# A change to a kernel

A Trainium2 kernel in Tile. Each change is traced through the code before it is run; then its result is given, and at the end why.

## The inputs

From the reference program:

~~~python
D_MODEL = 2048
BATCH = 1
SEQ = 256
DEPTH = 2
HEAD_DIM = 128
ATTN_WIDTH = D_MODEL // 2
N_Q_HEADS = ATTN_WIDTH // HEAD_DIM
N_KV_HEADS = N_Q_HEADS // 4
KV_WIDTH = N_KV_HEADS * HEAD_DIM
CONV_WIDTH = D_MODEL // 4
CONV_KERNEL = 31
SGU_WIDTH = D_MODEL // 4
SGU_HEAD_DIM = 128
SGU_HEADS = SGU_WIDTH // SGU_HEAD_DIM
CHUNK = 128
MIX_WIDTH = ATTN_WIDTH + CONV_WIDTH + SGU_WIDTH
IN_WIDTH = ATTN_WIDTH + 2 * KV_WIDTH + 2 * CONV_WIDTH + 2 * SGU_WIDTH
WINDOW = 128
BLOCK = 128
ROPE_THETA = 500000.0
ROT_DIM = HEAD_DIM // 4
D_FF = ((8 * D_MODEL // 3 + 255) // 256) * 256
EPS = 1e-6
kernel_name = "hybrid_parallel_groups_encoder"
_first_inputs = setup_inputs
_narrow_inputs = setup_inputs
~~~

The reference program's inputs, by name, type and shape:

~~~text
x: float32 [1, 256, 2048]
mix_norm_g: float32 [2, 2048]
w_in: float32 [2, 2048, 3584]
sink: float32 [2, 8]
conv_dw_w: float32 [2, 31, 512]
conv_dw_b: float32 [2, 512]
conv_ln_g: float32 [2, 512]
conv_ln_b: float32 [2, 512]
sgu_ln_g: float32 [2, 512]
sgu_ln_b: float32 [2, 512]
sgu_w: float32 [2, 4, 128, 128]
sgu_b: float32 [2, 4, 128]
w_out: float32 [2, 2048, 2048]
ffn_norm_g: float32 [2, 2048]
w_gate: float32 [2, 2048, 5632]
w_up: float32 [2, 2048, 5632]
w_down: float32 [2, 5632, 2048]
final_norm_g: float32 [2048]
~~~

## The kernel

This version passes the check below.

~~~python
import math
from collections import deque
from contextlib import ExitStack
import numpy as np
import concourse.bass as bass
import concourse.tile as tile
from concourse import mybir
from concourse._compat import with_exitstack
F32 = mybir.dt.float32
F32R = mybir.dt.float32r
AF = mybir.ActivationFunctionType
ALU = mybir.AluOpType
AX = mybir.AxisListType
PSUM = bass.MemoryType.PSUM
P = 128
D = 2048
S = 256
DEPTH = 2
KT = D // P
NQ, NKV = 8, 2
FF = 5632
FT = FF // P
TAPS = 31
HALO = TAPS // 2
EPS = 1e-6
NEG = -3.0e38
SCALE = 1.0 / math.sqrt(128.0)
CH = 2048
HC = CH // 2
OFF_Q, OFF_K, OFF_V, OFF_CA, OFF_CG, OFF_U, OFF_VS = 0, 1024, 1280, 1536, 2048, 2560, 3072
MIX_ORDER = [0, 1, 2, 3, 4, 5, 6, 7, 12, 13, 14, 15, 8, 9, 10, 11]
THIRDS = [(0, 16), (16, 16), (32, 12)]
C_G1, C_G2, C_GF = 0, 32, 64
C_L = 80
L_W, L_B, L_CG, L_CB, L_SINK, L_N = 0, 124, 128, 132, 136, 144
C_N = C_L + DEPTH * L_N
T_ID, T_MASK, T_COS, T_SIN, T_N = 0, 128, 640, 896, 1152
class Weights:
    AHEAD = 3
    def __init__(self, nc, w, raw_pool, split_pool):
        self.nc, self.w = nc, w
        self.n = w.shape[0]
        self.raw_pool, self.split_pool = raw_pool, split_pool
        self.raw, self.parts = {}, {}
        self.loaded = self.split_done = 0
        self.cur, self.off = -1, HC
    def load(self, pieces=1):
        i = self.loaded
        if i >= self.n:
            return
        t = self.raw_pool.tile([P, CH], F32, tag="raw", name=f"raw{i}")
        for k in range(pieces):
            c = slice(k * CH // pieces, (k + 1) * CH // pieces)
            self.nc.sync.dma_start(t[:, c], self.w[i, :, c])
        self.raw[i] = t
        self.loaded += 1
    def split(self, pieces=1):
        i = self.split_done
        if i >= 2 * self.n:
            return
        r = self.raw[i // 2][:, i % 2 * HC:(i % 2 + 1) * HC]
        h = self.split_pool.tile([P, HC], F32R, tag="wh", name=f"wh{i}")
        lo = self.split_pool.tile([P, HC], F32R, tag="wl", name=f"wl{i}")
        for k in range(pieces):
            c = slice(k * HC // pieces, (k + 1) * HC // pieces)
            self.nc.scalar.copy(out=h[:, c], in_=r[:, c])
            self.nc.vector.tensor_tensor(
                out=lo[:, c], in0=r[:, c], in1=h[:, c].bitcast(F32), op=ALU.subtract
            )
        self.parts[i] = (h, lo)
        self.split_done += 1
        if i % 2 == 1:
            self.raw.pop(i // 2)
            self.load()
    def take(self, n):
        if self.off == HC:
            self.parts.pop(self.cur, None)
            self.cur += 1
            self.off = 0
            while self.split_done <= min(self.cur + self.AHEAD, 2 * self.n - 1):
                self.split()
        h, lo = self.parts[self.cur]
        c = slice(self.off, self.off + n)
        self.off += n
        return h[:, c], lo[:, c]
class Side:
    def __init__(self):
        self.active = []
    def add(self, gen):
        self.active.append([0, gen])
    def tick(self):
        keep = []
        for item in self.active:
            if item[0] > 0:
                item[0] -= 1
                keep.append(item)
                continue
            try:
                n = next(item[1])
                item[0] = (n or 1) - 1
                keep.append(item)
            except StopIteration:
                pass
        self.active = keep
    def drain(self):
        while self.active:
            self.tick()
@with_exitstack
def encoder_kernel(
    ctx: ExitStack,
    tc: tile.TileContext,
    xT: bass.AP,
    w: bass.AP,
    cst: bass.AP,
    lrow: bass.AP,
    tab: bass.AP,
    out: bass.AP,
):
    nc = tc.nc
    consts = ctx.enter_context(tc.tile_pool(name="consts", bufs=1))
    acts = ctx.enter_context(tc.tile_pool(name="acts", bufs=1))
    raw_pool = ctx.enter_context(tc.tile_pool(name="raw", bufs=3))
    split_pool = ctx.enter_context(tc.tile_pool(name="split", bufs=4))
    tmp = ctx.enter_context(tc.tile_pool(name="tmp", bufs=2))
    ps = ctx.enter_context(tc.tile_pool(name="ps", bufs=5, space=PSUM))
    pm = ctx.enter_context(tc.tile_pool(name="pm", bufs=3, space=PSUM))
    W = Weights(nc, w, raw_pool, split_pool)
    side = Side()
    cs = consts.tile([P, C_N], F32, name="cs")
    tb = consts.tile([P, T_N], F32, name="tb")
    ones = consts.tile([P, P], F32, name="ones")
    eps = consts.tile([P, 1], F32, name="eps")
    mhalf = consts.tile([P, 2], F32, name="mhalf")
    zero = consts.tile([P, 1], F32, name="zero")
    nc.vector.memset(ones, 1.0)
    nc.vector.memset(eps, EPS)
    nc.vector.memset(mhalf, -0.5)
    nc.vector.memset(zero, 0.0)
    ident = tb[:, T_ID:T_ID + P]
    x = [acts.tile([P, S], F32, name=f"x{k}") for k in range(KT)]
    xs = [acts.tile([P, 2 * S], F32R, name=f"xs{k}") for k in range(KT)]
    hm = [acts.tile([P, 2, 2 * S], F32R, name=f"hm{k}") for k in range(KT // 2)]
    nc.sync.dma_start(cs, cst)
    nc.sync.dma_start(x[0], xT[:, 0, :])
    nc.sync.dma_start(x[1], xT[:, 1, :])
    W.load(pieces=4)
    for k in range(2, KT):
        nc.sync.dma_start(x[k], xT[:, k, :])
        if k in (5, 11):
            W.load()
    nc.sync.dma_start(tb, tab)
    def lcol(l, c, n=1):
        o = C_L + l * L_N + c
        return cs[:, o:o + n]
    def hm_part(i, part):
        return hm[i // 2][:, i % 2, part * S:(part + 1) * S]
    def hilo(dst_hi, dst_lo, src):
        nc.scalar.copy(out=dst_hi, in_=src)
        nc.vector.tensor_tensor(
            out=dst_lo, in0=src, in1=dst_hi.bitcast(F32), op=ALU.subtract
        )
    class Sums:
        def __init__(self, name):
            self.acc = tmp.tile([P, S], F32, tag="sqacc", name=f"sqacc_{name}")
            self.n = 0
        def add(self, k):
            if self.n == 0:
                nc.scalar.activation(self.acc, x[k], AF.Square)
            else:
                q = tmp.tile([P, S], F32, tag="sq", name="sq")
                nc.scalar.activation(q, x[k], AF.Square)
                nc.vector.tensor_tensor(out=self.acc, in0=self.acc, in1=q, op=ALU.add)
            self.n += 1
    def feed(k, gcol, sums):
        g = cs[:, gcol + k:gcol + k + 1]
        nc.scalar.activation(xs[k][:, :S], x[k], AF.Copy, scale=g)
        nc.vector.scalar_tensor_tensor(
            out=xs[k][:, S:], in0=x[k], scalar=g, in1=xs[k][:, :S].bitcast(F32),
            op0=ALU.mult, op1=ALU.subtract,
        )
        sums.add(k)
    def rstd_col(sq, n, name):
        pc = pm.tile([P, 512], F32, tag="pm", name=f"pc_{name}")
        for t in range(2):
            nc.tensor.matmul(
                pc[:, t:t + 1], sq[:, t * P:(t + 1) * P], ones[:, 0:1], start=True, stop=True
            )
        c0 = tmp.tile([P, 2], F32, tag="c0", name=f"c0_{name}")
        nc.vector.tensor_scalar(
            out=c0, in0=pc[:, 0:2], scalar1=1.0 / n, scalar2=EPS, op0=ALU.mult, op1=ALU.add
        )
        c1 = tmp.tile([P, 2], F32, tag="c1", name=f"c1_{name}", bufs=3)
        nc.gpsimd.tensor_tensor(out=c1, in0=c0, in1=mhalf, op=ALU.pow)
        dg = tmp.tile([P, 2, P], F32, tag="dg", name=f"dg_{name}")
        for t in range(2):
            nc.vector.tensor_scalar(
                out=dg[:, t, :], in0=ident, scalar1=c1[:, t:t + 1], scalar2=None, op0=ALU.mult
            )
        return c1, dg
    def rstd_bc(dg, name):
        pb = pm.tile([P, 512], F32, tag="pm", name=f"pb_{name}")
        nc.tensor.matmul(
            pb[:, :S], ones, dg.rearrange("p a b -> p (a b)"), start=True, stop=True
        )
        r = tmp.tile([P, S], F32, tag="rbc", name=f"rbc_{name}")
        nc.scalar.copy(out=r, in_=pb[:, :S])
        return r
    def norm_task(sums, st, name, delay=2, gap=3):
        if delay:
            yield delay
        st["col"], dg = rstd_col(sums.acc, D, name)
        yield gap
        st["bc"] = rstd_bc(dg, name)
    count = [0]
    def step():
        count[0] += 1
        if count[0] % 4 == 0:
            side.tick()
    def three(acc, wh, wl, xh, xl, first, last):
        nc.tensor.matmul(acc, wh, xh, start=first, stop=False)
        nc.tensor.matmul(acc, wh, xl, start=False, stop=False)
        nc.tensor.matmul(acc, wl, xh, start=False, stop=last)
    def xs_part(k, part):
        return xs[k][:, part * S:(part + 1) * S]
    def proj(kts, part, g):
        accs = [ps.tile([P, 512], F32, tag="ps", name=f"acc{i}") for i in range(g)]
        for i, k in enumerate(kts):
            wh, wl = W.take(g * P)
            for j in range(g):
                c = slice(j * P, (j + 1) * P)
                three(accs[j][:, :S], wh[:, c], wl[:, c], part(k, 0), part(k, 1),
                      i == 0, i == len(kts) - 1)
                step()
        return accs
    def proj_tok(width, g):
        accs = [ps.tile([P, 512], F32, tag="ps", name=f"acct{i}") for i in range(2)]
        for k in range(KT):
            wh, wl = W.take(width)
            for t in range(2):
                xh = xs[k][:, t * P:(t + 1) * P]
                xl = xs[k][:, S + t * P:S + (t + 1) * P]
                a = accs[t][:, :width]
                nc.tensor.matmul(a, xh, wh, start=(k == 0), stop=False)
                nc.tensor.matmul(a, xh, wl, start=False, stop=False)
                nc.tensor.matmul(a, xl, wh, start=False, stop=(k == KT - 1))
                for _ in range(width // 256):
                    step()
        return accs
    SWAP = [i + 16 if i < 16 else i - 16 for i in range(32)]
    def rope(t):
        sw = tmp.tile([32, 2, S], F32, tag="sw", name="sw", bufs=1)
        nc.vector.stream_shuffle(sw, t[:32], SWAP)
        cos = tb[:32, T_COS:T_COS + S].unsqueeze(1).to_broadcast([32, 2, S])
        sin = tb[:32, T_SIN:T_SIN + S].unsqueeze(1).to_broadcast([32, 2, S])
        nc.vector.tensor_tensor(out=sw, in0=sw, in1=sin, op=ALU.mult)
        nc.vector.tensor_tensor(out=t[:32], in0=t[:32], in1=cos, op=ALU.mult)
        nc.vector.tensor_tensor(out=t[:32], in0=t[:32], in1=sw, op=ALU.add)
    def attention(l, p, t, qT, kT, v, sc):
        g = p // 2
        yield 1
        pS = pm.tile([P, 2, S], F32, tag="pm", name="pS")
        for hh in range(2):
            nc.tensor.matmul(
                pS[:, hh, :], qT[:, hh, t * P:(t + 1) * P], kT[:, g, :], start=True, stop=True
            )
        yield 1
        sm = tmp.tile([P, 2, S + 1], F32, tag="sm", name="sm", bufs=4)
        mask = tb[:, T_MASK + t * S:T_MASK + (t + 1) * S].unsqueeze(1).to_broadcast([P, 2, S])
        nc.vector.scalar_tensor_tensor(
            out=sm[:, :, :S], in0=pS, scalar=sc[:, t:t + 1], in1=mask, op0=ALU.mult, op1=ALU.add
        )
        nc.vector.tensor_copy(sm[:, :, S], lcol(l, L_SINK + 2 * p, 2))
        nm = tmp.tile([P, 2], F32, tag="nm", name="nm", bufs=4)
        nc.vector.tensor_reduce(out=nm, in_=sm, axis=AX.X, op=ALU.max, negate=True)
        yield 1
        den = tmp.tile([P, 2], F32, tag="den", name="den", bufs=4)
        for hh in range(2):
            nc.scalar.activation(
                sm[:, hh, :], sm[:, hh, :], AF.Exp, bias=nm[:, hh:hh + 1],
                accum_out=den[:, hh:hh + 1],
            )
        yield 1
        rd = tmp.tile([P, 2], F32, tag="rd", name="rd", bufs=4)
        nc.vector.reciprocal(rd, den)
        for hh in range(2):
            nc.scalar.activation(
                sm[:, hh, :S], sm[:, hh, :S], AF.Copy, scale=rd[:, hh:hh + 1]
            )
        yield 1
        pT = pm.tile([P, 4, P], F32, tag="pm", name="pT")
        for hh in range(2):
            for kt in range(2):
                nc.tensor.transpose(
                    pT[:, 2 * hh + kt, :], sm[:, hh, kt * P:(kt + 1) * P], ident
                )
        yield 1
        pts = tmp.tile([P, 4, P], F32, tag="pts", name="pts")
        nc.scalar.copy(out=pts, in_=pT)
        yield 1
        po = pm.tile([P, 4, P], F32, tag="pm", name="po")
        for hh in range(2):
            for kt in range(2):
                nc.tensor.matmul(
                    po[:, hh, :], v[:, kt, g * P:(g + 1) * P], pts[:, 2 * hh + kt, :],
                    start=(kt == 0), stop=(kt == 1),
                )
        yield 1
        hilo(
            hm[p][:, :, t * P:(t + 1) * P], hm[p][:, :, S + t * P:S + (t + 1) * P], po[:, :2, :]
        )
    def glu(acc_a, acc_g, bc, cp):
        zg = tmp.tile([P, S], F32, tag="z", name="zg")
        nc.vector.tensor_tensor(out=zg, in0=acc_g[:, :S], in1=bc, op=ALU.mult)
        sg = tmp.tile([P, S], F32, tag="z2", name="sg")
        nc.scalar.activation(sg, zg, AF.Sigmoid)
        za = tmp.tile([P, S], F32, tag="z", name="za")
        nc.vector.tensor_tensor(out=za, in0=acc_a[:, :S], in1=bc, op=ALU.mult)
        nc.vector.tensor_tensor(out=cp[:, HALO:HALO + S], in0=za, in1=sg, op=ALU.mult)
    def conv_task(l, ready, cpads, ys):
        def wait(c):
            while len(ready) <= c:
                yield 1
        n = 0
        for c in range(4):
            yield from wait(c)
            cp, y = cpads[c], ys[c]
            nc.vector.tensor_scalar(
                out=y, in0=cp[:, 0:S], scalar1=lcol(l, L_W + c * TAPS), scalar2=lcol(l, L_B + c),
                op0=ALU.mult, op1=ALU.add,
            )
            for t in range(1, TAPS):
                nc.vector.scalar_tensor_tensor(
                    out=y, in0=cp[:, t:t + S], scalar=lcol(l, L_W + c * TAPS + t), in1=y,
                    op0=ALU.mult, op1=ALU.add,
                )
                n += 1
                if n % CONV_RATE == 0:
                    yield 1
        s = tmp.tile([P, S], F32, tag="cs", name="csum", bufs=1)
        nc.vector.tensor_tensor(out=s, in0=ys[0], in1=ys[1], op=ALU.add)
        nc.vector.tensor_tensor(out=s, in0=s, in1=ys[2], op=ALU.add)
        nc.vector.tensor_tensor(out=s, in0=s, in1=ys[3], op=ALU.add)
        yield 1
        pmean = pm.tile([P, 512], F32, tag="pm", name="pmean")
        nc.tensor.matmul(pmean[:, :S], ones, s, start=True, stop=True)
        yield 1
        mean = tmp.tile([P, S], F32, tag="z", name="mean")
        nc.scalar.mul(mean, pmean[:, :S], 1.0 / 512)
        s2 = tmp.tile([P, S], F32, tag="cs", name="csq", bufs=1)
        for c in range(4):
            nc.vector.tensor_tensor(out=ys[c], in0=ys[c], in1=mean, op=ALU.subtract)
            if c == 0:
                nc.scalar.activation(s2, ys[c], AF.Square)
            else:
                q = tmp.tile([P, S], F32, tag="sq", name="cq")
                nc.scalar.activation(q, ys[c], AF.Square)
                nc.vector.tensor_tensor(out=s2, in0=s2, in1=q, op=ALU.add)
        yield 1
        _, dg = rstd_col(s2, 512, "cv")
        yield 1
        r = rstd_bc(dg, "cv")
        for c in range(4):
            yn = tmp.tile([P, S], F32, tag="z", name="yn")
            nc.vector.tensor_tensor(out=yn, in0=ys[c], in1=r, op=ALU.mult)
            sl = tmp.tile([P, S], F32, tag="z2", name="sl")
            nc.scalar.activation(
                sl, yn, AF.Silu, bias=lcol(l, L_CB + c), scale=lcol(l, L_CG + c)
            )
            hilo(hm_part(8 + c, 0), hm_part(8 + c, 1), sl)
    def sgu_v(l, t, acc, rc, lr):
        vg = tmp.tile([P, 512], F32, tag="vg", name="vg")
        nc.scalar.activation(vg, acc, AF.Gelu, scale=rc[:, t:t + 1])
        st = tmp.tile([P, 6], F32, tag="bst", name="bst")
        nc.vector.bn_stats(out=st, in_=vg)
        mv = tmp.tile([P, 2], F32, tag="bmv", name="bmv")
        nc.vector.bn_aggr(out=mv, in_=st)
        ve = tmp.tile([P, 1], F32, tag="bve", name="bve")
        nc.vector.tensor_scalar(out=ve, in0=mv[:, 1:2], scalar1=EPS, scalar2=None, op0=ALU.add)
        rs = tmp.tile([P, 1], F32, tag="brs", name="brs")
        nc.gpsimd.tensor_tensor(out=rs, in0=ve, in1=mhalf[:, 0:1], op=ALU.pow)
        nc.vector.scalar_tensor_tensor(
            out=vg, in0=vg, scalar=mv[:, 0:1], in1=lr[:, 0:512], op0=ALU.subtract, op1=ALU.mult
        )
        nc.vector.scalar_tensor_tensor(
            out=vg, in0=vg, scalar=rs, in1=lr[:, 512:1024], op0=ALU.mult, op1=ALU.add
        )
        return vg
    def sgu_mix(vn, lr, spb):
        for h in range(4):
            psp = pm.tile([P, 4, P], F32, tag="pm", name="psp")
            for t in range(2):
                nc.tensor.matmul(
                    psp[:, t, :], vn[t][:, h * P:(h + 1) * P],
                    lr[:, 1536 + h * P:1536 + (h + 1) * P], start=True, stop=True,
                )
            yield 1
            bs = lr[:, 1024 + h * P:1024 + (h + 1) * P].unsqueeze(1).to_broadcast([P, 2, P])
            nc.vector.tensor_tensor(
                out=spb[h].rearrange("p (a b) -> p a b", a=2), in0=psp[:, :2, :], in1=bs,
                op=ALU.add,
            )
            yield 1
    def sgu_u(h, acc, bc, spb):
        z = tmp.tile([P, S], F32, tag="z", name="zu")
        nc.vector.tensor_tensor(out=z, in0=acc[:, :S], in1=bc, op=ALU.mult)
        ug = tmp.tile([P, S], F32, tag="z2", name="ug")
        nc.scalar.activation(ug, z, AF.Gelu)
        m = tmp.tile([P, S], F32, tag="z", name="mu")
        nc.vector.tensor_tensor(out=m, in0=ug, in1=spb[h], op=ALU.mult)
        hilo(hm_part(12 + h, 0), hm_part(12 + h, 1), m)
    W.split(pieces=2)
    sums = Sums("in")
    for k in range(KT):
        feed(k, C_G1, sums)
        if k % 4 == 1 and k < 10:
            W.split()
    CONV_RATE = 2
    for l in range(DEPTH):
        st1 = {}
        side.add(norm_task(sums, st1, f"a{l}"))
        lr = consts.tile([P, 2048], F32, tag="lr", name=f"lr{l}")
        nc.sync.dma_start(lr, lrow[l])
        cpads = [tmp.tile([P, S + 2 * HALO], F32, tag="cpad", name=f"cpad{c}", bufs=4)
                 for c in range(4)]
        ys = [tmp.tile([P, S], F32, tag="cy", name=f"cy{c}", bufs=4) for c in range(4)]
        for c in range(4):
            nc.gpsimd.memset(cpads[c][:, :HALO], 0.0)
            nc.gpsimd.memset(cpads[c][:, HALO + S:], 0.0)
        ready = []
        side.add(conv_task(l, ready, cpads, ys))
        accs = proj(range(KT), xs_part, 4)
        bc, rc = st1["bc"], st1["col"]
        for c in range(2):
            glu(accs[c], accs[2 + c], bc, cpads[c])
            ready.append(c)
        sc = tmp.tile([P, 2], F32, tag="sc", name="sc")
        nc.vector.tensor_scalar(out=sc, in0=rc, scalar1=SCALE, scalar2=None, op0=ALU.mult)
        for c in range(2, 4):
            a = proj(range(KT), xs_part, 1)[0]
            g = proj(range(KT), xs_part, 1)[0]
            glu(a, g, bc, cpads[c])
            ready.append(c)
        kT = tmp.tile([P, 2, S], F32, tag="kT", name="kT", bufs=1)
        for g in range(2):
            a = proj(range(KT), xs_part, 1)[0]
            nc.vector.tensor_tensor(out=kT[:, g, :], in0=a[:, :S], in1=bc, op=ALU.mult)
        rope(kT)
        v = tmp.tile([P, 2, S], F32, tag="v", name="v", bufs=1)
        va = proj_tok(256, 1)
        for t in range(2):
            nc.scalar.activation(v[:, t, :], va[t][:, :S], AF.Copy, scale=rc[:, t:t + 1])
        for p in range(4):
            qT = tmp.tile([P, 2, S], F32, tag="qT", name="qT", bufs=2)
            for hh in range(2):
                a = proj(range(KT), xs_part, 1)[0]
                nc.scalar.copy(out=qT[:, hh, :], in_=a[:, :S])
            rope(qT)
            for t in range(2):
                side.add(attention(l, p, t, qT, kT, v, sc))
        va = proj_tok(512, 1)
        vn = [sgu_v(l, t, va[t], rc, lr) for t in range(2)]
        spb = [tmp.tile([P, S], F32, tag="spb", name=f"spb{h}", bufs=4) for h in range(4)]
        mix_done = sgu_mix(vn, lr, spb)
        def delayed(gen, n):
            yield n
            yield from gen
        side.add(delayed(mix_done, 3))
        ua = []
        for h in range(4):
            ua.append(proj(range(KT), xs_part, 1)[0])
            if h >= 2:
                sgu_u(h - 2, ua[h - 2], bc, spb)
        sgu_u(2, ua[2], bc, spb)
        sgu_u(3, ua[3], bc, spb)
        sums = Sums(f"f{l}")
        def mix_part(i, part):
            return hm_part(i, part)
        accs = proj(MIX_ORDER, mix_part, 4)
        for m in range(KT):
            a = accs[m] if m < 4 else proj(MIX_ORDER, mix_part, 1)[0]
            nc.vector.tensor_tensor(out=x[m], in0=x[m], in1=a[:, :S], op=ALU.add)
            feed(m, C_G2 + l * KT, sums)
        st2 = {}
        side.add(norm_task(sums, st2, f"b{l}"))
        last_layer = l == DEPTH - 1
        sums = Sums(f"n{l}")
        for f0, fn in THIRDS:
            for j in range(fn):
                ag = proj(range(KT), xs_part, 1)[0]
                au = proj(range(KT), xs_part, 1)[0]
                bc2 = st2["bc"]
                z = tmp.tile([P, S], F32, tag="z", name="zf")
                nc.vector.tensor_tensor(out=z, in0=ag[:, :S], in1=bc2, op=ALU.mult)
                sg = tmp.tile([P, S], F32, tag="z2", name="sf")
                nc.scalar.activation(sg, z, AF.Silu)
                u = tmp.tile([P, S], F32, tag="z", name="uf")
                nc.vector.tensor_tensor(out=u, in0=au[:, :S], in1=bc2, op=ALU.mult)
                h = tmp.tile([P, S], F32, tag="z3", name="hf")
                nc.vector.tensor_tensor(out=h, in0=u, in1=sg, op=ALU.mult)
                hilo(hm_part(j, 0), hm_part(j, 1), h)
            for m in range(KT):
                a = proj(range(fn), hm_part, 1)[0]
                nc.vector.tensor_tensor(out=x[m], in0=x[m], in1=a[:, :S], op=ALU.add)
                if f0 + fn == FT:
                    if last_layer:
                        sums.add(m)
                        nc.scalar.activation(
                            x[m], x[m], AF.Copy, scale=cs[:, C_GF + m:C_GF + m + 1]
                        )
                    else:
                        feed(m, C_G1 + (l + 1) * KT, sums)
    _, dg = rstd_col(sums.acc, D, "fin")
    r = rstd_bc(dg, "fin")
    for k in range(KT):
        nc.vector.tensor_tensor(out=x[k], in0=x[k], in1=r, op=ALU.mult)
        nc.sync.dma_start(out[:, k, :], x[k])
def _pack_weights(w_in, w_out, w_gate, w_up, w_down):
    total = DEPTH * (w_in.shape[1] * w_in.shape[2] + D * D + 3 * D * FF)
    chunks = np.empty((total // (P * CH), P, CH), np.float32)
    pos = [0]
    def put(m, kts, col, g):
        n = len(kts) * g
        rows = m.reshape(-1, P, m.shape[1])
        seg = rows[list(kts), :, col:col + g].transpose(1, 0, 2).reshape(P, n)
        done = 0
        while done < n:
            c, o = divmod(pos[0], CH)
            k = min(n - done, CH - o)
            chunks[c, :, o:o + k] = seg[:, done:done + k]
            done += k
            pos[0] += k
    full = range(KT)
    for l in range(DEPTH):
        wi = w_in[l]
        first = np.concatenate(
            [wi[:, OFF_CA:OFF_CA + 256], wi[:, OFF_CG:OFF_CG + 256]], axis=1
        )
        put(first, full, 0, 512)
        for c in range(2, 4):
            put(wi, full, OFF_CA + c * P, P)
            put(wi, full, OFF_CG + c * P, P)
        for g in range(NKV):
            put(wi, full, OFF_K + g * P, P)
        put(wi, full, OFF_V, 256)
        for h in range(NQ):
            put(wi, full, OFF_Q + h * P, P)
        put(wi, full, OFF_VS, 512)
        for h in range(4):
            put(wi, full, OFF_U + h * P, P)
        put(w_out[l], MIX_ORDER, 0, 512)
        for m in range(4, KT):
            put(w_out[l], MIX_ORDER, m * P, P)
        for f0, fn in THIRDS:
            for j in range(f0, f0 + fn):
                put(w_gate[l], full, j * P, P)
                put(w_up[l], full, j * P, P)
            for m in range(KT):
                put(w_down[l], range(f0, f0 + fn), m * P, P)
    assert pos[0] == chunks.shape[0] * CH
    return chunks
def _tables():
    tab = np.zeros((P, T_N), np.float32)
    tab[:, T_ID:T_ID + P] = np.eye(P, dtype=np.float32)
    q = np.arange(S)[:, None]
    k = np.arange(S)[None, :]
    mask = np.where(np.abs(q - k) <= 128, 0.0, NEG).astype(np.float32)
    tab[:, T_MASK:T_MASK + S] = mask[:P]
    tab[:, T_MASK + S:T_MASK + 2 * S] = mask[P:]
    pos = np.arange(S, dtype=np.float32)
    inv = np.float32(500000.0) ** (-np.arange(0, 32, 2, dtype=np.float32) / np.float32(32))
    ang = inv[:, None].astype(np.float32) * pos[None, :]
    tab[:16, T_COS:T_COS + S] = np.cos(ang)
    tab[16:32, T_COS:T_COS + S] = np.cos(ang)
    tab[:16, T_SIN:T_SIN + S] = -np.sin(ang)
    tab[16:32, T_SIN:T_SIN + S] = np.sin(ang)
    return tab
def _rows(a):
    return np.broadcast_to(a.reshape(1, -1), (P, a.size))
def kernel(**inputs):
    import concourse.bacc as _bacc
    from concourse.bass_utils import run_bass_kernel_spmd as _run
    a = {k: np.asarray(v) for k, v in inputs.items()}
    cst = np.empty((P, C_N), np.float32)
    lrow = np.empty((DEPTH, P, 2048), np.float32)
    cst[:, C_GF:C_GF + KT] = a["final_norm_g"].reshape(KT, P).T
    for l in range(DEPTH):
        cst[:, C_G1 + l * KT:C_G1 + (l + 1) * KT] = a["mix_norm_g"][l].reshape(KT, P).T
        cst[:, C_G2 + l * KT:C_G2 + (l + 1) * KT] = a["ffn_norm_g"][l].reshape(KT, P).T
        o = C_L + l * L_N
        cw = a["conv_dw_w"][l].reshape(TAPS, 4, P).transpose(2, 1, 0)
        cst[:, o + L_W:o + L_W + 4 * TAPS] = cw.reshape(P, 4 * TAPS)
        cst[:, o + L_B:o + L_B + 4] = a["conv_dw_b"][l].reshape(4, P).T
        cst[:, o + L_CG:o + L_CG + 4] = a["conv_ln_g"][l].reshape(4, P).T
        cst[:, o + L_CB:o + L_CB + 4] = a["conv_ln_b"][l].reshape(4, P).T
        cst[:, o + L_SINK:o + L_SINK + 8] = _rows(a["sink"][l])
        lrow[l, :, 0:512] = _rows(a["sgu_ln_g"][l])
        lrow[l, :, 512:1024] = _rows(a["sgu_ln_b"][l])
        lrow[l, :, 1024:1536] = _rows(a["sgu_b"][l])
        lrow[l, :, 1536:2048] = a["sgu_w"][l].transpose(2, 0, 1).reshape(P, 512)
    arrays = {
        "xT": np.ascontiguousarray(a["x"].reshape(S, KT, P).transpose(2, 1, 0)),
        "w": _pack_weights(a["w_in"], a["w_out"], a["w_gate"], a["w_up"], a["w_down"]),
        "cst": cst,
        "lrow": lrow,
        "tab": _tables(),
    }
    nc = _bacc.Bacc("TRN2", target_bir_lowering=False, num_devices=1)
    args = [
        nc.dram_tensor(k, v.shape, mybir.dt.from_np(v.dtype), kind="ExternalInput").ap()
        for k, v in arrays.items()
    ]
    args.append(nc.dram_tensor("out", (P, KT, S), F32, kind="ExternalOutput").ap())
    with tile.TileContext(nc) as tc:
        encoder_kernel(tc, *args)
    r = _run(nc, [arrays], core_ids=[0])
    got = r.results[0]["out"]
    return np.ascontiguousarray(got.transpose(2, 1, 0).reshape(1, S, D))
~~~

## The check

Each version is built for the chip and then run in the instruction-level simulator with its race detector on. The run must end, and the outputs must be finite and agree with the reference within bounds. A version can fail by a data race, a semaphore race, a deadlock, NaN or inf, wrong values, a read of memory that it has not written, or a refusal by the build. The simulator fills memory that was never written with NaN and refuses most reads of bytes that still belong to an earlier tile. Tile gives a tile its slot at its first write; tiles of one tag take their slots in the order in which the code first writes them, while other ready work may be reordered; a deadlock over slots is found when the kernel is built.

## Change 1, to the kernel above

~~~diff
--- before.py
+++ after.py
@@ -28,7 +28,10 @@
 CH = 2048
 HC = CH // 2
 OFF_Q, OFF_K, OFF_V, OFF_CA, OFF_CG, OFF_U, OFF_VS = 0, 1024, 1280, 1536, 2048, 2560, 3072
-MIX_ORDER = [0, 1, 2, 3, 4, 5, 6, 7, 12, 13, 14, 15, 8, 9, 10, 11]
+MIX_FIRST = [0, 1, 2, 3, 4, 5, 6, 7, 12, 13, 14, 15]
+MIX_CONV = [8, 9, 10, 11]
+N_EARLY = 8
+OUT_REST = [(late, m) for i in range(8) for late, m in ((0, 8 + i), (1, i))]
 THIRDS = [(0, 16), (16, 16), (32, 12)]
 C_G1, C_G2, C_GF = 0, 32, 64
 C_L = 80
@@ -320,22 +323,23 @@
         def wait(c):
             while len(ready) <= c:
                 yield 1
-        n = 0
-        for c in range(4):
-            yield from wait(c)
-            cp, y = cpads[c], ys[c]
-            nc.vector.tensor_scalar(
-                out=y, in0=cp[:, 0:S], scalar1=lcol(l, L_W + c * TAPS), scalar2=lcol(l, L_B + c),
-                op0=ALU.mult, op1=ALU.add,
-            )
-            for t in range(1, TAPS):
-                nc.vector.scalar_tensor_tensor(
-                    out=y, in0=cp[:, t:t + S], scalar=lcol(l, L_W + c * TAPS + t), in1=y,
-                    op0=ALU.mult, op1=ALU.add,
-                )
-                n += 1
-                if n % CONV_RATE == 0:
-                    yield 1
+        for c0 in (0, 2):
+            pair = (c0, c0 + 1)
+            yield from wait(c0 + 1)
+            for t in range(TAPS):
+                for c in pair:
+                    cp, y, wt = cpads[c], ys[c], lcol(l, L_W + c * TAPS + t)
+                    if t == 0:
+                        nc.vector.tensor_scalar(
+                            out=y, in0=cp[:, 0:S], scalar1=wt, scalar2=lcol(l, L_B + c),
+                            op0=ALU.mult, op1=ALU.add,
+                        )
+                    else:
+                        nc.vector.scalar_tensor_tensor(
+                            out=y, in0=cp[:, t:t + S], scalar=wt, in1=y,
+                            op0=ALU.mult, op1=ALU.add,
+                        )
+                yield CONV_GAP
         s = tmp.tile([P, S], F32, tag="cs", name="csum", bufs=1)
         nc.vector.tensor_tensor(out=s, in0=ys[0], in1=ys[1], op=ALU.add)
         nc.vector.tensor_tensor(out=s, in0=s, in1=ys[2], op=ALU.add)
@@ -414,7 +418,7 @@
         feed(k, C_G1, sums)
         if k % 4 == 1 and k < 10:
             W.split()
-    CONV_RATE = 2
+    CONV_GAP = 2
     for l in range(DEPTH):
         st1 = {}
         side.add(norm_task(sums, st1, f"a{l}"))
@@ -473,13 +477,17 @@
         sgu_u(2, ua[2], bc, spb)
         sgu_u(3, ua[3], bc, spb)
         sums = Sums(f"f{l}")
-        def mix_part(i, part):
-            return hm_part(i, part)
-        accs = proj(MIX_ORDER, mix_part, 4)
-        for m in range(KT):
-            a = accs[m] if m < 4 else proj(MIX_ORDER, mix_part, 1)[0]
+        def residual(m, a):
             nc.vector.tensor_tensor(out=x[m], in0=x[m], in1=a[:, :S], op=ALU.add)
+        def finish(m, kts):
+            residual(m, proj(kts, hm_part, 1)[0])
             feed(m, C_G2 + l * KT, sums)
+        for m, a in enumerate(proj(MIX_FIRST, hm_part, 4)):
+            residual(m, a)
+        for m in range(4, N_EARLY):
+            residual(m, proj(MIX_FIRST, hm_part, 1)[0])
+        for kind, m in OUT_REST:
+            finish(m, MIX_CONV if kind else MIX_FIRST + MIX_CONV)
         st2 = {}
         side.add(norm_task(sums, st2, f"b{l}"))
         last_layer = l == DEPTH - 1
@@ -547,9 +555,11 @@
         put(wi, full, OFF_VS, 512)
         for h in range(4):
             put(wi, full, OFF_U + h * P, P)
-        put(w_out[l], MIX_ORDER, 0, 512)
-        for m in range(4, KT):
-            put(w_out[l], MIX_ORDER, m * P, P)
+        put(w_out[l], MIX_FIRST, 0, 512)
+        for m in range(4, N_EARLY):
+            put(w_out[l], MIX_FIRST, m * P, P)
+        for late, m in OUT_REST:
+            put(w_out[l], MIX_CONV if late else MIX_FIRST + MIX_CONV, m * P, P)
         for f0, fn in THIRDS:
             for j in range(f0, f0 + fn):
                 put(w_gate[l], full, j * P, P)
~~~

### Trace

1. The diff, hunk by hunk.
 - Constants: `MIX_ORDER` becomes `MIX_FIRST` (12 indices) and `MIX_CONV` (8 to 11), plus `N_EARLY = 8` and `OUT_REST`, sixteen pairs (0,8),(1,0),(0,9),(1,1)…(0,15),(1,7).
 - `conv_task`: the taps of two channels alternate on VectorE, reading `cpads` and writing `ys`, with one `yield CONV_GAP` per tap index.
 - `CONV_RATE` becomes `CONV_GAP = 2`.
 - Output projection: partial products of m = 0..7 without the conv rows, then m = 8..15 full, interleaved with the conv rows of m = 0..7. It touches `hm`, `x`, `xs`, `sums` and the "ps" tag.
 - `_pack_weights`: the same order on the host.

2. Weight order. The kernel takes 12 pieces of 512 columns, then 4 x 12 pieces of 128, then for each pair 16 or 4 pieces of 128. The host puts `MIX_FIRST, 0, 512`, then m = 4..7 over `MIX_FIRST`, then `OUT_REST` with the same condition. The columns are 6144 + 6144 + 8 x (2048 + 512) = 32768, which is 16 x 2048 as before. The first two parts are each 6 halves of `HC` = 1024, and the rest is 20 halves, so no `take` crosses a half and the next phase starts aligned. The order agrees.

3. Arithmetic of the residual. m = 0..3 get `residual` from the group of four, m = 4..7 from single calls, and (1, 0..7) adds the four conv rows and then calls `feed`. m = 8..15 get one full sum. Each m is fed exactly once: 8,0,9,1,…,15,7. `Sums.add` starts with `n == 0` whatever k is, so starting at m = 8 is sound. Each `proj` opens with `i == 0` and closes with `i == len(kts) - 1`, and both lists work with `len`. Does `feed` overwrite an `xs` that is still needed? The last reader of the old `xs` is the u projection, already written before this phase. The sum over the two parts is complete.

4. PSUM. `proj(…, 4)` first-writes four of five "ps" slots, and their readers, `residual`, follow immediately. Later calls hold one slot each. `ua` is consumed before this phase. The slots cannot lock here.

5. The conv arithmetic itself. For t = 0, `y` is set from `cp[:, 0:S]` with weight and bias, and for t = 1..30 it accumulates. The two channels of a pair have separate `y` tiles, so alternating them leaves each channel's sum in the same order. `wait(c0 + 1)` holds until `ready` has 2 or 4 entries, which come after the matching `glu` calls. The sources are written first.

6. Pace of the side task. Is the conv result traced before `MIX_CONV` is read? `Side.tick` sets `item[0] = (n or 1) - 1`; with `yield 2` this is 1, so the next tick only decrements and the one after resumes. A tap index therefore costs two ticks. `side.tick()` runs on every fourth `step`. Every call here has a multiple of four steps, so the phase stays aligned.

7. Ticks are counted from the moment `ready` reaches 2, after the first `proj(…, 4)`. Until then `wait` yields 1, so the task resumes on tick 1.
 - Pair (0,1): t = 0 at tick 1, t = 15 at tick 31, t = 30 at tick 61.
 - Resumption at tick 63. `ready` reached 4 after tick 16, so pair (2,3) has t = 0 at tick 63 and t = 30 at tick 123.
 - Resumption at tick 125: csum. Tick 126: `pmean`. Tick 127: mean and squares. Tick 128: `rstd_col`. Tick 129: `rstd_bc` and the four `hilo(hm_part(8 + c, 0), …)`.
 So the conv rows are first written in the trace at tick 129.

8. Ticks supplied by the main line after that same moment.
 - c = 2,3: four projections of 16 steps, 16 ticks.
 - K: two, 8 ticks, total 24.
 - V: `proj_tok(256)`, 32 steps, 8 ticks, total 32.
 - Q: eight, 32 ticks, total 64.
 - `proj_tok(512)`: 64 steps, 16 ticks, total 80.
 - U: four, 16 ticks, total 96.
 - `proj(MIX_FIRST, hm_part, 4)`: 48 steps, 12 ticks, total 108.
 - m = 4..7: 4 x 12 steps, 12 ticks, total 120.
 - (0, 8): the first twelve indices give 3 ticks, total 123.
 Index 12 of this call is `hm_part(8, 0)`. The tick at its fourth conv index is number 124, and that one only decrements.

9. Does any other line write or drain first? `side.drain` is not called anywhere in the loop, and `finish` does not test whether the conv task is done. `hm[4]` and `hm[5]` hold parts 8 to 11. Their only writers are the conv `hilo` and, later, the feed-forward `hilo(hm_part(j, …))`. `attention` writes `hm[0..3]` and `sgu_u` writes parts 12..15. In layer 0 neither tile has a write before the matmuls of m = 8, indices 12 to 15. The dependency tracking follows the order of the code, so a write traced six ticks later cannot feed that read; it becomes a later write behind the read.

10. Is the old pace different? It had 120 counted taps with a one-tick yield every two, 60 ticks, and the tail ended near tick 65, well before 96. The new 124 ticks for the taps alone account for the change. In layer 1 the same trip would read the feed-forward values left in those tiles, but layer 0 comes first.

11. Remaining places. Attention of the last head pair is added by tick 64, and its last piece is written within about nine ticks, before tick 96. The SGU mix is added at tick 80 with a delay of 3, and its eight yields end near tick 92; `spb[0]` is used at or after tick 92 and is written early in that run. These were unaffected by the diff.

12. Forecast. The read of `hm[4]` and `hm[5]` by the (0, 8) projection of layer 0 precedes any write to them on every schedule, because it is fixed by the trace order, 123 ticks against 129. The bytes read were never written. The expected first failure is that unwritten read; NaN in the output or stale values in layer 1 would only be its later effects.

Verdict before the run: it reads memory that it has not written, or goes out of bounds (chance of passing: 3 in 100).

### Result

The version read memory that it had not written, or went out of bounds.

~~~text
RuntimeError: Attempt to read data for sbuf tensor hm4_122 (id: 48) accessed memory that's uninitialized
~~~

## Trying a fix

Steps 7 to 9 found this fault: sbuf tensor hm4_122 in the message is the hm[4] that (0, 8) reads at hm_part(8, 0), before the conv hilo is traced. The repair must place that hilo before the OUT_REST loop; a drain there keeps CONV_GAP = 2.

~~~diff
--- before.py
+++ after.py
@@ -487,4 +487,5 @@
         for m in range(4, N_EARLY):
             residual(m, proj(MIX_FIRST, hm_part, 1)[0])
+        side.drain()
         for kind, m in OUT_REST:
             finish(m, MIX_CONV if kind else MIX_FIRST + MIX_CONV)
~~~

After 120 ticks the drain supplies ticks 121 to 129, so all four conv hilo pairs precede the first conv read in both layers. The wait cannot spin, since ready holds 4 entries. Attention and the SGU mix have ended, so the tail competes for no "pm" slot; only conv tiles remain in flight. The weight order is untouched. The remaining risk is a fault in the split projection that the early stop hid, and the counts argue against one. Chance of passing: 94 in 100.

The patched version passed the check.

The run confirms that `side.drain()` before the `OUT_REST` loop closes the fault, in the simulator only, since the patched version was not run on a chip. The patch cures it. It gives up spreading ticks 121 to 129 over the projection. "only conv tiles remain in flight" holds for the side tasks' tiles; weight tiles are in flight too. `CONV_GAP = 1` is another place: the tail would end at tick 67.

## Why change 1 failed

Two rules decide this. By the code of `Side.tick`, a generator's instructions exist only once it is ticked; and in straight code without a manual dependency Tile makes a read wait for a write only if that write is traced before it. The kernel before the change had no guard either; its faster tap pace alone put the conv `hilo` ahead of the output projection. A chip would be harmed: the matmuls would take leftover SBUF bytes in layer 0 and feed-forward values in layer 1 (not run).

The trace in hindsight. The forecast was right. Steps 7 to 9 decided it, and they hold. The recount gives the same 16 + 8 + 8 + 32 + 16 + 16 + 12 + 12 + 3 = 123, and step 10's 60 and 65 also hold. The message confirms the unwritten read, and the patched version, which forces the write first at an unchanged `CONV_GAP`, passed. The layer 1 stale values in step 10 remain not run. No step rested on left-out lines.

To carry over. When a change alters the yield pace of a side generator or the number of main-line steps, or moves the reads of the generator's output, count its ticks to the last write against the main line's ticks to the first read, unless the code drains the generator or waits on a completion flag before that read.
